# A change to a kernel

A Trainium2 kernel in raw Bass. Each change is traced through the code before it is run; then its result is given, and at the end why.

## The inputs

From the reference program:

~~~python
D_MODEL = 1024
BATCH = 1
SEQ = 256
DEPTH = 1
HEAD_DIM = 64
RWKV_HEADS = 8
RWKV_WIDTH = RWKV_HEADS * HEAD_DIM
ATT_HEADS = 8
ATT_WIDTH = ATT_HEADS * HEAD_DIM
IDX_HEADS = 8
IDX_DIM = 64
DECAY_RANK = 64
AAA_RANK = 64
GATE_RANK = 128
MAX_TOPK = 256
Q_BLOCK = 128
ROPE_THETA = 10000.0
D_FF = ((8 * D_MODEL // 3 + 255) // 256) * 256
NORM_EPS = 1e-6
LNX_EPS = 64e-5
RWKV_COLS = 3 * RWKV_WIDTH + DECAY_RANK + AAA_RANK + GATE_RANK
ATT_COLS = 3 * ATT_WIDTH
IDX_COLS = IDX_HEADS * IDX_DIM + IDX_DIM + IDX_HEADS
GATE_COLS = 2 * D_MODEL
IN_COLS = RWKV_COLS + ATT_COLS + IDX_COLS + GATE_COLS
GDN_HEADS = 8
GDN_DK = 128
GDN_DV = 128
GDN_CONV = 4
GDN_CHUNK = 64
DIL_PATTERN = ((128, 1), (512, 4), (2048, 16))
DIL_HEADS_PER_GROUP = 4
DIL_HD = 128
DIL_BLOCK = 128
N_EXPERTS = 64
TOP_K = 8
N_GROUPS = 8
TOPK_GROUPS = 4
D_EXPERT = 256
D_SHARED = 256
ROUTE_SCALE = 2.5
MOE_TOKEN_BLOCK = 512
EPS = 1e-6
GDN_QK_W = GDN_HEADS * GDN_DK
GDN_V_W = GDN_HEADS * GDN_DV
def setup_inputs(seed=0):
    out = dict(first_inputs(seed))
    for name, value in second_inputs(seed + 1).items():
        if name != "x":
            out[name + "_2"] = value
    return out
def setup_inputs(seed=0):
    import zlib
    import numpy as np
    out = dict(_drawn_inputs(seed))
    spreads = {}
    factors = {'k_k': 4.288,
     'lnx_b': 3.96,
     'g_mix_2': 2.706,
     'gdn_norm_g_2': 3.918,
     'dil_q_norm_g_2': 5.75,
     'dil_k_norm_g_2': 4.901}
    for name, (base, spread) in spreads.items():
        noise = np.random.default_rng([zlib.crc32(name.encode()), seed]).standard_normal(out[name].shape)
        drawn = base * np.exp(spread * noise) if base else spread * noise
        out[name] = __import__('jax').numpy.asarray(drawn.astype(out[name].dtype))
    for name, factor in factors.items():
        out[name] = (out[name] * factor).astype(out[name].dtype)
    return out
~~~

## The kernel

This version passes the check below. Parts that the changes do not touch are left out, as marked.

~~~python
from contextlib import ExitStack
import numpy as np
import concourse.bass as bass
from concourse import mybir
F32 = mybir.dt.float32
F32R = mybir.dt.float32r
ACT = mybir.ActivationFunctionType
ALU = mybir.AluOpType
AX = mybir.AxisListType
P = 128
D = 1024
S = 256
KD = D // P
TB = S // P
HEADS = 8
HD = 64
RW = HEADS * HD
RT = RW // P
DFF = 2816
TOPK = 64
NEG = -1.0e30
RWKV_COLS = 3 * RW + 64 + 64 + 128
ATT0 = RWKV_COLS
IDXQ0 = ATT0 + 3 * RW
IDXK0 = IDXQ0 + HEADS * HD
GATE0 = IDXK0 + HD + HEADS
# ... lines 27 to 32 stand in the diff
RING_PARTS = ((0, ASIDE_2, (0, 1, 2, 3, 4, 5), ()), (ASIDE_2, ASIDE_2 + ASIDES_2, (0, 1, 2, 5), (3, 4)),
              (ASIDE_2 + ASIDES_2, ASIDE_2 + ASIDES_2 + 10, (0, 1, 2, 3, 5, 4), ()))
GH = 8
DH = 12
GDN_COLS = 4 * GH * P
DIL0 = GDN_COLS + 2 * GH
GATE0_2 = DIL0 + 3 * DH * P
T_GQ, T_GK, T_GV, T_GZ, T_DQ, T_DK, T_DV, T_GATE2 = 0, 8, 16, 24, 32, 44, 56, 68
EXPERTS = 64
DE = 256
TOP_E = 8
GROUPS = 8
TOP_G = 4
ROUTE_SCALE = 2.5
CAP = 32
BLOCKS = EXPERTS + S * TOP_E // (CAP + 1)
EIGHTS = (BLOCKS + 7) // 8
HALVES = (BLOCKS + 3) // 4
PLACES = 8 * EIGHTS
SHARED_OUT_AT = range(12, 28, 2)
# ... lines 53 to 62 left out
def constants():
# ... lines 64 to 67 left out
    parts.append(("half_ident", sh == th))
    parts.append(("half_upper", np.concatenate([sh < th, sh <= th], 1)))
    parts.append(("before", np.tile((np.arange(8)[None, :] < np.arange(8)[:, None]).reshape(1, 64), (P, 1))))
    parts.append(("share", np.tile(BLOCKS * (np.arange(EXPERTS)[None, :] + 1) // EXPERTS, (P, 1))))
    parts.append(("pick", np.tile(np.arange(63)[None, :] == 31, (P, 1))))
    for level in range(6):
        half = 1 << level
        pair = (sh // (2 * half) == th // (2 * half)) & (sh // half % 2 == 0) & (th // half % 2 == 1)
        parts.append((f"half_level{level}", pair))
    parts.append(("half_causal", np.where(sh <= th, 0.0, NEG)))
    parts.append(("within", np.tile(np.arange(S)[None, :] % HD != 0, (P, 1))))
    parts.append(("head_ones", s // HD == t // HD))
# ... lines 80 to 82 left out
    for g, (window, step) in enumerate(((128, 1), (512, 4), (2048, 16))):
        gap = s - np.arange(-P, P)[None, :]
        ok = (gap >= 0) & (gap <= window) & (gap % step == 0)
        parts.append((f"dil{g}", np.where(ok, 0.0, NEG)))
    at = 0
# ... lines 88 to 90 left out
    return np.concatenate([a.astype(np.float32) for _, a in parts], 1)
GROUPS_OF_SIGNALS = {
    "pe_turned": [("norm1_turned", 1), ("normed_turned", 4), ("vectors_turned", 1), ("x_turned", 2), ("v_turned", 2), ("bk_turned", 4), ("att_v_turned", 2),
                  ("y_turned", 2), ("rows_turned", 1), ("gv_turned", 2), ("gk_turned", 2), ("d_v_turned", 2)],
    "pe_sums_of_squares": [("kk_summed", 1), ("square_sum_1", 1),
                           ("pair_out_made", 3), ("square_sum_3", 2), ("qk_row_sums", 1), ("head_sums", 1),
                           ],
    "act_squares": [("squares_act_0", 1), ("kk_squared", 1), ("y_squared", 2), ("squares_act_1", 4),
                    ("squares_act_3", 4), ("qk_squared", 4), ("head_squared", 3), ("squares_act_4", 4)],
    "act_roots": [("root_0", 1), ("kk_norm", 1), ("y_std", 2), ("root_1", 1), ("root_3", 2),
                  ("qk_root", 1), ("head_root", 1), ("root_4", 1)],
    "dve_variances": [("root_input", 1), ("variance_0", 1), ("y_var", 2), ("variance_1", 1), ("variance_3", 2),
                      ("qk_var", 1), ("head_var", 1), ("variance_4", 1)],
    "dve_logs": [("soft_abs", 1), ("soft_one", 1), ("kd_log", 1)],
    "act_exps": [("rate_exp", 1), ("soft_exp", 1), ("soft_ln", 1), ("kd_ready", 1)],
    "products_made": [("prods_made", 4), ("g_prods_made", 2)],
    "carried_made": [("x_made", 4), ("g_carried", 3)],
    "solution_made": [("sa_made", 4), ("g_solved", 4)],
    "solution_copied": [("sa_copied", 4), ("g_new_copied", 4)],
    "output_made": [("y_made", 4), ("g_out_made", 4)],
# ... lines 111 to 116 stand in the diff
    "exps_turned": [("probs_turned", 2), ("d_probs_turned", 8)],
    "exps_copied": [("probs_t_ready", 3), ("d_probs_t_ready", 8)],
    "mix_made": [("att_made", 2), ("d_mixed", 8)],
    "mix_normed": [("att_normed", 2), ("d_scaled", 2)],
    "mix_turned": [("att_turned", 2), ("d_turned", 2)],
    "mix_copied": [("y_att_copied", 2), ("y_dil_ready", 2)],
    "pe_before_blocks": [("experts_counted", 1), ("places_made", 1), ("u_turned", 2), ("rows_summed", 4)],
    "dve_milestones": [("norm1_ready", 1), ("one_less_ka_ready", 1), ("token_shifted", 1), ("kk_inverse", 1), ("kk_ready", 1), ("cum_ready", 2), ("bk_ready", 2), ("ar_ready", 1), ("bonus_ready", 1),
                       ("rates_summed", 1), ("qk_scaled", 1), ("keys_ready", 1), ("kq_decayed", 1), ("head_inverse", 1), ("router_scaled", 1), ("logits_copied", 1), ("divisor_made", 1), ("logits_ready", 1), ("divisor_copied", 1), ("first_pair_scaled", 1), ("experts_chosen", 1),
                       ("shared_hid_made", 1)],
    "pe_milestones": [("idx_multiplied", 3), ("kk_spread", 1), ("lora_out", 2), ("bonus_summed", 1), ("mods_turned", 1), ("ba_multiplied", 1), ("gc_all_spread", 1),
                      ("gc_spread", 2), ("shift_routed", 1), ("gain_spread", 1), ("h_turned", 4), ("routed", 1), ("logits_turned", 1), ("divisor_spread", 1)],
    "act_milestones": [("u_written", 1), ("idx_rows_copied", 1), ("kidx_ready", 1), ("bonus_scaled", 1), ("eg_ready", 1), ("decay_exp", 2), ("d_v_copied", 2), ("shift_copied", 1), ("gain_copied", 1), ("h_copied", 3), ("scores_ready", 1), ("last_h_copied", 1),
                       ("u_heads_made", 2), ("shared_silu_made", 1)],
    "pe_table": [("table_summed", 1), ("choices_turned", 1), ("table_spread", 1), ("weights_turned", 1), ("weights_spread", 1)],
    "dve_table": [("table_numbered", 1), ("choices_placed", 1), ("table_marked", 1), ("table_ready", 1), ("weights_ready", 1)],
}
IN_GROUP = {name: (group, sum(n for _, n in names[:i]))
            for group, names in GROUPS_OF_SIGNALS.items() for i, (name, _) in enumerate(names)}
class Chain:
# ... lines 137 to 142 left out
def build(nc, fp, out):
    ctx = ExitStack()
    with ctx:
# ... lines 146 to 153 left out
        def sig(name):
            name = IN_GROUP.get(name, (name, 0))[0]
            if name not in sems:
                sems[name] = ctx.enter_context(nc.semaphore(name))
            return sems[name]
        def reached(name, n):
            return sig(name), n + IN_GROUP.get(name, (name, 0))[1]
        ncst = fp["consts"].shape[1]
        cst = sb("cst", [P, ncst])
        ring, ring_r = sb_two("ring", [P, SLOTS, SLOT])
        h, h_r = sb_two("h", [P, KD, S])
        u, u_r = sb_two("u", [P, KD, S])
        proj, proj_r = sb_two("proj", [P, 84, S])
# ... lines 167 to 170 left out
        delta, delta_r = sb_two("delta", [P, KD, S])
        extra, extra_r = sb_two("extra", [P, KD, S])
        whole = ctx.enter_context(nc.sbuf_tensor("whole", [1, PLACES + EXPERTS], mybir.dt.int32))
# ... lines 174 to 200 left out
        def ring_places():
            places, loads, user = [], [0] * SLOTS, [None] * SLOTS
            for first, end, slots, heads in RING_PARTS:
                for n in range(first, end):
                    slot = slots[(n - first) % len(slots)]
                    loads[slot] += 1
                    places.append((slot, loads[slot], user[slot]))
# ... lines 208 to 244 left out
        class Split:
            def __init__(self, heads, xh, xl):
                self.heads, self.xh, self.xl = heads, xh, xl
            def head(self, act, at):
# ... lines 249 to 251 left out
                act.activation(self.heads[at.buffer], ring[:, at.slot, :], ACT.Copy).then_inc(hi_made, 1)
            def rest(self, dve, at):
                dve.wait_ge(hi_made, at.split + 1)
                dve.tensor_tensor(ring_r[:, at.slot, :], ring[:, at.slot, :], self.heads[at.buffer].bitcast(F32), ALU.subtract) \
# ... lines 256 to 268 left out
        def multiply_split(pe, sp_, at, products, halves=None):
# ... lines 270 to 303 left out
        def rows_by(hid, first, end):
            return [(kt * D + m * P, hid[kt], bank[m // 2][:, m % 2 * S:(m % 2 + 1) * S], first and kt == 0 and m % 2 == 0, end and kt == 1)
                    for kt in range(2) for m in range(KD)]
        def columns(w, width, base=0):
            return lambda at: w[:, bass.ds(at.c * width + base, width)].rearrange("(k p) n -> p k n", p=P)
        def rows(w, tiles):
            return lambda at: w[bass.ds(at.c * (tiles * P), tiles * P), :].rearrange("(k p) n -> p k n", p=P)
        def columns_of_pair(w, base):
            return lambda at: w[:, bass.ds(at.pair * CH + base, CH)].rearrange("(k p) n -> p k n", p=P)
        def load(sp, place, count, source, linear=True):
            def body(at):
# ... lines 315 to 319 left out
                sp.dma_start(ring[:, at.slot, :].rearrange("p (k n) -> p k n", k=src.shape[1]), src) \
# ... lines 321 to 334 left out
        class Aside:
# ... lines 336 to 342 left out
            def head(self, act, c):
                at = self.at(c)
                if self.first + c < ASIDES_2:
                    act.wait_ge(fill[at.slot], at.filled)
                    act.wait_ge(multiplied, at.n - (1 if self.first + c >= 2 else 2))
                    act.activation(self.heads(c), ring[:, at.slot, :], ACT.Copy).then_inc(hi_made, 1)
            def rest(self, dve, c):
                at = self.at(c)
                if self.first + c < ASIDES_2:
                    dve.wait_ge(hi_made, at.split + 1)
                    dve.tensor_tensor(ring_r[:, at.slot, :], ring[:, at.slot, :], self.heads(c).bitcast(F32), ALU.subtract) \
                       .then_inc(lo_ready, 1)
            def multiply(self, pe, count):
                for _ in range(count):
# ... lines 357 to 360 left out
                    if i == 0:
                        if self.first + c == 8:
                            pe.wait_ge(*reached("input_heads_moved", 16))
                        if self.first + c == 12:
                            pe.wait_ge(*reached("input_rests_moved", 16))
# ... lines 366 to 383 left out
        class FirstAside:
# ... lines 385 to 393 left out
            def modulate(self, pe, count):
                for _ in range(count):
# ... lines 396 to 402 left out
                    for c, at in chunks:
                        last = pe.matmul(mod_place(bank[6 if group == 1 else 7], c)[:, CH:2 * CH], c_act[:, k:k + 1], ring[:, at.slot, k * CH:(k + 1) * CH],
# ... lines 405 to 408 left out
            def copy_modulation(self, act, groups):
                while self.copied < MOD_GROUPS[groups]:
# ... lines 411 to 413 left out
                    act.activation(mod_place(delta, c)[:, group, :], mod_place(bank[6 if group == 1 else 7], c)[:, CH:2 * CH], ACT.Copy).then_inc(sig("mod_copied"), 1)
                    self.copied += 1
            def multiply(self, pe, count):
                for _ in range(count):
# ... lines 418 to 423 left out
                    last = pe.matmul(self.bank(c)[:, m * S:(m + 1) * S], ring[:, at.slot, k * CH + m * P:k * CH + (m + 1) * P],
# ... lines 425 to 645 left out
        def flat_of(ap):
            return ap.rearrange("p k t -> p (k t)")
# ... lines 648 to 658 left out
        g_prods = by_block(delta.rearrange("p k t -> p (k t)"))
# ... lines 660 to 683 left out
        d_max, d_sum = small[:, 80:88], small[:, 96:104]
        router = extra[:, 0:2, :].rearrange("p a n -> p (a n)").rearrange("p (k n) -> p k n", k=KD)
        router_b = work[:, 3, 768:768 + EXPERTS]
        router_scaled = extra[:, 2:4, :].rearrange("p a n -> p (a n)").rearrange("p (k n) -> p k n", k=KD)
        logits_e, shift_row = bank[1][:, S:S + TB * EXPERTS].rearrange("p (b n) -> p b n", b=TB), work[:, 3, 2 * EXPERTS:3 * EXPERTS]
        logit_rows, both_halves = extra[:, 5, :], extra[:, 4, 0:EXPERTS]
        token_squares, divisor_rows = small[:, 20:28].rearrange("p (b i) -> p b i", b=TB), bank[3][:, S:2 * S]
        places_e, counts_e, ends = bank[1][:, 0:2 * EXPERTS], bank[3][0:EXPERTS, 130:131], bank[3][0:EXPERTS, 192:192 + EXPERTS]
        sel_e, left_e, comb_e = (work[:, 3, (4 + 2 * i) * EXPERTS:(6 + 2 * i) * EXPERTS].rearrange("p (b n) -> p b n", b=TB) for i in range(3))
        sc_e = work[:, 3, 0:TB * EXPERTS].rearrange("p (b n) -> p b n", b=TB)
        best_e = work[:, 4, 0:128].rearrange("p (b g n) -> p b g n", b=TB, g=GROUPS)
        gs_e = work[:, 4, 128:144].rearrange("p (b g) -> p b g", b=TB)
        more_e, same_e = (work[:, 4, 256 + i * 128:384 + i * 128].rearrange("p (b g j) -> p b g j", b=TB, g=GROUPS) for i in range(2))
        rank_e, top_e = (work[:, 4, i:i + TB * GROUPS].rearrange("p (b g) -> p b g", b=TB) for i in (144, 160))
        sum_e = work[:, 4, 176:178]
        out_tok = work[:, 0:2, :]
        h_tok = delta.rearrange("p k t -> p (k t)").rearrange("p (b d) -> p b d", b=TB)
        gain_row = work[:, 9, :]
        chosen_e = work[:, 2, 768:768 + TB * EXPERTS].rearrange("p (b n) -> p b n", b=TB)
# ... lines 703 to 712 stand in the diff
        last_down = [flat_of(h[:, :, :]), flat_of(work[:, 0:2, :])]
        last_heads, last_rests = (flat_of(extra_r[:, 4 * i:4 * i + 4, :]) for i in range(2))
        def place_of_piece(e, kind):
            return 3 * e + (0, 1, 5)[kind]
        piece_order = sorted((place_of_piece(e, kind), e, kind) for e in range(EXPERTS) for kind in range(3))
        at_place = {at: (e, kind) for at, e, kind in piece_order}
        u_heads, u_rests = (t.rearrange("p k t -> p (k t)").rearrange("p (b k q) -> p b k q", b=TB, k=KD) for t in (extra_r[:, :, :], h_r[:, :, :]))
        in_blocks = [t.rearrange("p (k n) -> p k n", k=KD) for t in (flat_of(work[:, 0:2, :]), flat_of(u[:, :, :]))]
        out_heads, out_rests = flat_of(proj_r[:, 80:84, :]), work_r[:, 3, :]
        shared_silu, shared_hid = work[:, 5, 0:512], work[:, 6, 0:512]
        last_hid_turned = work[:, 5, 640:768]
        block_silu, block_hid = ([work[:, w, 512 + i * P:512 + (i + 1) * P] for i in range(2)] for w in (5, 6))
        hid_turned = work[:, 6, 768:1024].rearrange("p (i n) -> p i n", i=2)
        chosen = work_r[:, 7, 0:512].rearrange("p (b i n) -> p b i n", b=TB, i=8)
        weighted = work[:, 7, 512:1024].rearrange("p (b i n) -> p b i n", b=TB, i=8)
        back = [work_r[:, 8, i * 512:(i + 1) * 512] for i in range(2)]
        row_weight = [small[:, 200 + 2 * i:202 + 2 * i] for i in range(2)]
        by_expert = lambda at, n: work[0:EXPERTS, 4, at:at + n]
        rows_e, more_n, least_n = by_expert(0, 512), by_expert(512, 9), by_expert(522, 9)
# ... lines 732 to 735 left out
        pieces_of, ends_of = whole[:, 0:PLACES], whole[:, PLACES:PLACES + EXPERTS]
# ... lines 737 to 775 left out
        class Out:
            def __init__(self, name, heads, first, second, sources, gate, merged_before):
                self.before = INPUTS_BEFORE[name]
                self.pieces = sources
# ... lines 780 to 786 left out
        def act_out(act, place, o, chunks, early=0, gates=False, finished=None, followed=True, behind=None):
# ... lines 788 to 794 left out
            for i, src in list(enumerate(o.pieces))[early:]:
# ... lines 796 to 818 left out
        def dve_out(dve, place, o, chunks, first_gated, write, early=0, gates=False, finished=None, behind=None):
# ... lines 820 to 822 left out
            for i, src in list(enumerate(o.pieces))[early:]:
# ... lines 824 to 897 left out
        class Half:
            def __init__(self, n):
                self.n, self.q, self.half, self.odd = n, n // 2, n % 2, n // 2 % 2
                self.pairs = min(4, BLOCKS - 4 * n) // 2
# ... lines 902 to 906 left out
        def row_to_all(pe, dst, rows_, i, k, first=True):
# ... lines 908 to 945 left out
        mod_rows = delta[0:97, :, :]
# ... lines 947 to 949 left out
        normf_squared, h_scale = small[:, 192:200], delta[:, 0, :]
# ... lines 951 to 970 left out
        split_in = Split([flat_of(proj_r[:, 46 + 8 * i:54 + 8 * i, :]) for i in range(2)],
                         [proj_r[:, 62 + 4 * i:66 + 4 * i, :] for i in range(2)], [proj_r[:, 70 + 4 * i:74 + 4 * i, :] for i in range(2)])
        split_free = Split([flat_of(proj_r[:, 8 * i:8 + 8 * i, :]) for i in range(2)],
                           [proj_r[:, 16 + 4 * i:20 + 4 * i, :] for i in range(2)], [proj_r[:, 24 + 4 * i:28 + 4 * i, :] for i in range(2)])
        split_in_2 = Split([flat_of(proj_r[:, 52 + 8 * i:60 + 8 * i, :]) for i in range(2)],
                           [proj_r[:, 68 + 4 * i:72 + 4 * i, :] for i in range(2)], [proj_r[:, 76 + 4 * i:80 + 4 * i, :] for i in range(2)])
        split_first_2 = Split([flat_of(proj_r[:, 16:24, :])] * 2, split_in_2.xh, split_in_2.xl)
# ... lines 978 to 986 left out
        heads_2 = [flat_of(proj_r[:, t:t + 8, :]) for t in (0, 36)]
# ... lines 988 to 997 left out
        def _(sp):
# ... lines 999 to 1051 left out
                load(sp, place, count, columns(fp["w_in_2"][0], CH, first * CH))
            load(sp, place, 14, columns(fp["w_in_2"][0], CH, DIL0))
            sp.wait_ge(over, 4 * 4)
            sp.dma_start(u_r[:, :, :].bitcast(F32), proj_r[:, 68:76, :].bitcast(F32)).then_inc(sig("input_heads_moved"), 16)
            load(sp, place, 8, columns(fp["w_in_2"][0], CH, DIL0 + 14 * CH))
            sp.wait_ge(over, 4 * 5)
            sp.dma_start(delta_r[:, :, :].bitcast(F32), proj_r[:, 76:84, :].bitcast(F32)).then_inc(sig("input_rests_moved"), 16)
            load(sp, place, 4, columns(fp["w_in_2"][0], CH, DIL0 + 22 * CH))
            sp.wait_ge(over, 4 * 6)
            sp.dma_start(router, fp["w_router_2"][0].rearrange("(k p) n -> p k n", p=P)).then_inc(sig("router_loaded"), 16)
            sp.dma_start(router_b, fp["router_bias_2"].to_broadcast([P, EXPERTS])).then_inc(sig("router_loaded"), 16)
            load(sp, place, 4, columns(fp["w_up_gdn_2"][0], CH))
            load(sp, place, 2, columns(fp["w_up_dil_2"][0], 512))
            load(sp, place, 4, columns(fp["w_out_2"][0], CH))
            def rows_of(dst, k):
                return dst.rearrange("p (k n) -> p k n", k=k)
            sp.wait_ge(multiplied, place.n - 5)
            sp.dma_start(rows_of(shared_into[0], KD), fp["w_sh_gate_2"][0].rearrange("(k p) n -> p k n", p=P)).then_inc(sig("shared_gate_loaded"), 16)
            sp.wait_ge(multiplied, place.n - 4)
            sp.dma_start(rows_of(shared_into[1], KD), fp["w_sh_up_2"][0].rearrange("(k p) n -> p k n", p=P)).then_inc(sig("shared_up_loaded"), 16)
# ... lines 1072 to 1081 stand in the diff
                    if kind_before < 2:
# ... lines 1083 to 1095 stand in the diff
                sp.dma_start(out[0, b * P:(b + 1) * P, at], out_tok[:, b, at]).then_inc(sig("out_written"), 16)
            sp.wait_ge(*reached("out_written", 64))
        @block.gpsimd
        def _(pool):
            st = Stages(pool)
            pool.memset(mod_rows, 0.0)
            pool.wait_ge(*reached("consts_loaded", 16))
            link = Chain(pool, sig("pool_chain"))
            def rope(first, end, exchanged):
                for t, turned, tmp in ROPES[first:end]:
                    pool.tensor_tensor(tmp, t, spread(const("cos"), t.shape[1]), ALU.mult)
                pool.wait_ge(*reached("halves_exchanged", exchanged * 16))
                for t, turned, tmp in ROPES[first:end]:
                    ins = pool.tensor_tensor(turned, turned, spread(const("signed_sin"), t.shape[1]), ALU.mult)
                link(ins)
                for t, turned, tmp in ROPES[first:end]:
                    ins = pool.tensor_tensor(t, tmp, turned, ALU.add)
                ins.then_inc(sig("roped"), 1)
            pool.wait_ge(*reached("kidx_ready", 1))
            pool.wait_ge(evacuated, 2 + 2)
            rope(0, 2, 8)
            st.end()
            st.end()
            def between_masks(lv):
                if lv == 3:
                    pool.wait_ge(*reached("bonus_scaled", 1))
                    pool.tensor_tensor(bonus, bonus, proj[:, T_R:T_R + RT, :], ALU.mult).then_inc(sig("bonus_terms"), 1)
            rwkv_solver.pool(pool, between_masks)
            st.end()
            pool.drain().then_inc(sig("hid_split"), 3)
            for i in range(DFF // CH):
                pool.wait_ge(*reached("pair_evacuated", 2 * (i + 3)))
                pool_split(pool, *(flat_of(ap) for ap in (ffn_tmp[(i + 2) % 3], ffn_h[:, 2 * i:2 * i + 2, :], ffn_l[:, 2 * i:2 * i + 2, :])))
            st.end()
            g_solver.pool(pool, lambda lv: None)
            for c in range(1, CHUNKS - 1):
                pool.wait_ge(*reached("g_state_ready", c))
                pool.tensor_tensor(g_decayed, g_state, chunk_decay[:, c - 1, :].rearrange("p (h o) -> p h o", o=1).to_broadcast([P, GH, P]), ALU.mult).then_inc(sig("g_state_decayed"), 1)
            st.end()
            st.end()
            st.end()
            pool.wait_ge(*reached("divisor_copied", 1))
# ... lines 1138 to 1153 stand in the diff
            st = Stages(act)
            place = Stream()
            act.drain().then_inc(evacuated, 2)
            act.wait_ge(*reached("root_input", 1))
            act.activation(small[:, 250:251], small[:, 251:252], ACT.Sqrt)
            act.wait_ge(*reached("x_loaded", 48))
            for b in range(TB):
                ins = act.activation(work[:, 6 + b, :], x_tok[:, b, :], ACT.Square, accum_out=token_sums[:, b:b + 1])
            ins.then_inc(sig("squares_act_0"), 1)
            act.wait_ge(*reached("variance_0", 1))
            act.activation(token_sums, token_sums, ACT.Sqrt).then_inc(sig("root_0"), 1)
            split_in.head(act, Chunk(place, 0, 0, None))
            act.wait_ge(*reached("norm1_ready", 1))
            for i in range(4):
                act.wait_ge(*reached("normed_turned", i + 1))
                for k in (2 * i, 2 * i + 1):
                    ins = act.activation(split_in.tiles(k)[0], turned_tile(k), ACT.Copy, scale=v("norm1_g", k))
                ins.then_inc(sig("input_heads"), 1)
            for k in range(KD):
                if k % 2 == 0:
# ... lines 1174 to 1342 left out
            act.activation(split_first_2.heads[0], ring[:, first.slot, :], ACT.Copy).then_inc(hi_made, 1)
# ... lines 1344 to 1362 left out
            copy_to = lambda base, func: lambda c, src: act.activation(proj[:, bass.ds(c * 2 + base, 2), :], src, func)
# ... lines 1364 to 1466 left out
            for i, (b, slot_) in enumerate(dil_items):
# ... lines 1468 to 1484 left out
                if i in INPUTS_AT_TURNED:
                    act.activation(out_2.first.xh[i - 5], out_2.pieces[i - 5], ACT.Copy).then_inc(sig("input_heads"), 1)
# ... lines 1487 to 1494 left out
            def copy_of_pair(i):
                return act.activation(h_tok[:, :, i * S:(i + 1) * S], turned_pair(i), ACT.Copy)
# ... lines 1497 to 1527 left out
            def first_into(k_half, kind):
                if k_half == 0:
                    act.wait_ge(*reached(f"piece_loaded_{kind}", 16))
                return act.activation(into_copy[k_half][0][:, kind * D:(kind + 1) * D], pieces[:, 1 + kind, k_half * D:(k_half + 1) * D], ACT.Copy)
# ... lines 1532 to 1539 left out
            copy_of_pair(3).then_inc(sig("last_h_copied"), 1)
# ... lines 1541 to 1551 left out
            def out_heads_of(half):
                part = half.part
                act.wait_ge(*reached("back_ready", 2 * (half.q + 1)))
                act.wait_ge(*reached("blocks_out_made", half.n + 1))
                act.activation(out_heads[part], psum[part, 6:8, :].rearrange("p b n -> p (b n)"), ACT.Copy,
                               scale=row_weight[half.odd][part, half.half:half.half + 1]).then_inc(sig("out_heads_made"), 1)
            def copy_filled(half, step):
                if half.fills:
                    act.wait_ge(*reached("blocks_filled", half.q * 4 + (5 + step)))
                    act.activation(flat_pair(in_blocks[1 - half.odd][:, 2 * step:2 * step + 2, :]), bank[4], ACT.Copy).then_inc(sig("blocks_copied_in"), 1)
            def silu_of(half, i):
                m = 2 * half.n + i
                act.wait_ge(*reached("block_into_made", 2 * m + 2))
                act.activation(block_silu[i], hid_bank(half)[:, 0:P], ACT.Silu).then_inc(sig("block_silu_made"), 1)
            def down_of_block(half, j, part):
                b = 4 * half.n + j
                if part == 0:
                    if half.n:
                        act.wait_ge(*reached("blocks_out_made", half.n))
                    piece = act.value_load(pieces_of[:, b:b + 1], min_val=1, max_val=3 * EXPERTS)
# ... lines 1572 to 1578 stand in the diff
                    ins.then_inc(sig("down_copied"), 1)
            down_from = []
            act.wait_ge(*reached("table_ready", 1))
            for half in halves_of_blocks:
                if half.n == 0:
                    act.wait_ge(*reached("piece_loaded_5", 16))
                    act.activation(down_copy[0][:, 0:D], pieces[:, 6, 0:D], ACT.Copy)
                    act.activation(down_copy[0][:, D:2 * D], pieces[:, 6, D:2 * D], ACT.Copy).then_inc(sig("down_copied"), 1)
                silu_of(half, 0)
                if half.n == 0:
                    act.wait_ge(*reached("weights_turned", 1))
                    act.activation(rows_e[:, S:2 * S], bank[1][0:EXPERTS, S:2 * S], ACT.Copy).then_inc(sig("table_copied"), 1)
                    act.wait_ge(*reached("shared_gate_made", 1))
                    act.activation(shared_silu, bank[0], ACT.Silu).then_inc(sig("shared_silu_made"), 1)
                    down_of_block(half, 1, 0)
                    down_of_block(half, 1, 1)
                if half.pairs == 1:
                    act.wait_ge(*reached("block_hid_turned", half.n + 1))
                    act.activation(last_hid_turned, hid_bank(half)[:, 0:P], ACT.Copy).then_inc(sig("block_hid_copied"), 1)
                    out_heads_of(halves_of_blocks[half.n - 1])
# ... lines 1599 to 1627 left out
        def _(dve):
# ... lines 1629 to 1635 left out
            dve.tensor_scalar(token_sums, token_sums, 1.0 / D, 1e-6, ALU.mult, ALU.add).then_inc(sig("variance_0"), 1)
# ... lines 1637 to 1852 left out
            dve.tensor_scalar(rs[:, :], bank[7][:, 0:S], 1.0 / D, 1e-6, ALU.mult, ALU.add).then_inc(sig("variance_1"), 1)
# ... lines 1854 to 1891 left out
            dve.tensor_scalar(rs[:, :], bank[6][:, 0:S], 1.0 / D, 1e-12, ALU.mult, ALU.add).then_inc(sig("variance_3"), 1)
# ... lines 1893 to 1906 left out
            dve.tensor_scalar(h_scale, bank[7][:, 0:S], 1.0 / D, 1e-6, ALU.mult, ALU.add).then_inc(sig("variance_3"), 1)
# ... lines 1908 to 2027 left out
            for i, (b, slot_) in enumerate(dil_items):
# ... lines 2029 to 2042 left out
                if i == 7:
                    for half in range(2):
                        out_2.first.input_rest(dve, half, out_2.before + half, out_2.pieces[half])
# ... lines 2046 to 2084 left out
            dve.tensor_scalar(divisor, divisor, 1.0 / D, 1e-6, ALU.mult, ALU.add).then_inc(sig("variance_4"), 1)
# ... lines 2086 to 2109 left out
            link(dve.tensor_tensor(same_e, same_e, const("before").rearrange("p (o g j) -> p o g j", o=1, g=GROUPS).to_broadcast([P, TB, GROUPS, GROUPS]), ALU.mult))
# ... lines 2111 to 2129 left out
            dve.tensor_scalar(spare_e, ends[:, EXPERTS - 1:EXPERTS], -1.0, float(BLOCKS), ALU.mult, ALU.add)
# ... lines 2131 to 2133 left out
            dve.tensor_copy(ends_of, ends_row[0:1])
# ... lines 2135 to 2159 left out
                eight_of = lambda t: t[:, :, q * 8:q * 8 + 8].rearrange("p b (i o) -> p b i o", o=1).to_broadcast([P, TB, 8, CAP])
                dve.wait_ge(*reached("blocks_chosen", q + 1))
                dve.tensor_tensor(weighted, chosen.bitcast(F32), eight_of(weight_at), ALU.mult).then_inc(sig("blocks_weighted"), 1)
            def way_back(q, odd):
                dve.wait_ge(*reached("back_turned", q + 1))
                dve.tensor_scalar(back[odd], bank[4], 0.0, None, ALU.is_gt).then_inc(sig("back_ready"), 1)
                dve.tensor_reduce(row_weight[odd], bank[4].rearrange("p (j n) -> p j n", j=2), AX.X, ALU.add).then_inc(sig("back_ready"), 1)
            def out_rests_of(half):
                part = half.part
                dve.wait_ge(*reached("out_heads_made", half.n + 1))
                dve.scalar_tensor_tensor(out=out_rests[part], in0=psum[part, 6:8, :].rearrange("p b n -> p (b n)"),
                                         scalar=row_weight[half.odd][part, half.half:half.half + 1],
                                         in1=out_heads[part].bitcast(F32), op0=ALU.mult, op1=ALU.subtract).then_inc(sig("out_rests_made"), 1)
            def piece_of(b):
                return dve.value_load(pieces_of[:, b:b + 1], min_val=1, max_val=3 * EXPERTS)
            def copy_into(m, k_half, j, piece):
                if m and j == 0:
                    dve.wait_ge(*reached("block_into_made", 2 * m - 1 + k_half))
                if k_half == 0:
                    dve.wait_ge(sig("pieces_in"), piece + 1)
# ... lines 2180 to 2193 stand in the diff
                copy_into(0, k_half, 1, by_block[1])
            link(dve.tensor_reduce(sum_e, comb_e, AX.X, ALU.add))
            link(dve.reciprocal(sum_e, sum_e))
            for b in range(TB):
                ins = dve.tensor_scalar(comb_e[:, b, :], comb_e[:, b, :], sum_e[:, b:b + 1], ROUTE_SCALE, ALU.mult, ALU.mult)
            ins.then_inc(sig("weights_ready"), 1)
            for half in halves_of_blocks:
                if half.pairs == 2:
                    by_block = [piece_of(4 * half.n + 2 + j) for j in range(2)]
                    for j in range(2):
                        copy_into(2 * half.n + 1, 0, j, by_block[j])
                if half.pairs == 1:
                    last_pieces = [piece_of(4 * half.n + j) for j in range(2)]
                    down_of_last(0, last_pieces[0])
                hid_of(half, 0)
                if half.pairs == 2:
                    for j in range(2):
                        copy_into(2 * half.n + 1, 1, j, by_block[j])
                if half.n == 0:
                    dve.wait_ge(*reached("weights_spread", 1))
                    dve.tensor_copy(weight_at.rearrange("p b n -> p (b n)"), bank[3][:, TB * PLACES:2 * TB * PLACES]).then_inc(sig("weights_copied"), 1)
                    dve.wait_ge(*reached("weights_copied", 1))
# ... lines 2216 to 2228 left out
                    hid_of(half, 1)
                if half.n + 1 < HALVES:
                    copy_into(2 * half.n + 2, 0, 1, by_block[1])
                    for j in range(2):
                        copy_into(2 * half.n + 2, 1, j, by_block[j])
                if half.n == 0:
                    dve.wait_ge(*reached("shared_silu_made", 1))
                    dve.wait_ge(*reached("shared_up_made", 1))
                    dve.tensor_tensor(shared_hid, shared_silu, bank[2], ALU.mult).then_inc(sig("shared_hid_made"), 1)
            last = halves_of_blocks[-1]
            for n in range(2):
                dve.wait_ge(*reached("last_heads_made", n + 1))
                dve.scalar_tensor_tensor(out=last_rests[last.part, n * 512:(n + 1) * 512], in0=bank[4 + n][last.part],
                                         scalar=row_weight[last.odd][last.part, last.half:last.half + 1],
                                         in1=last_heads[last.part, n * 512:(n + 1) * 512].bitcast(F32), op0=ALU.mult, op1=ALU.subtract).then_inc(sig("last_rests_made"), 1)
            for n in range(2):
                for b in range(TB):
                    at = slice(n * 512, n * 512 + 512)
                    dve.wait_ge(*reached("rows_summed", 2 * n + b + 1))
# ... lines 2248 to 2254 stand in the diff
            st = Stages(pe)
            place = Stream()
            pe.wait_ge(*reached("x_loaded", 48))
            stage = work[:, 2, :]
            pe.transpose(bank[2][:, 0:KD], stage[0:KD, 0:P], ident[0:KD, 0:KD]).then_inc(sig("norm1_turned"), 1)
            for i in range(4):
                pe.wait_ge(*reached("x_scaled", 1 + i // 2))
                for k in (2 * i, 2 * i + 1):
                    for b in range(TB):
                        last = pe.transpose(turned_tile(k)[:, b * P:(b + 1) * P], x_normed[:, b, k * P:(k + 1) * P], ident)
                last.then_inc(sig("normed_turned"), 1)
            pe.wait_ge(*reached("vectors_loaded", 16 * (len(VROWS) + 1)))
            for n, at, o in ((VA, 0, 0), (VB, P, VA), (VC, 2 * P, VA + VB)):
                last = pe.transpose(bank[1][:, o:o + n], stage[0:n, at:at + P], ident[0:n, 0:n])
            last.then_inc(sig("vectors_turned"), 1)
            at = Chunk(place, 0, 0, None)
            pe.wait_ge(evacuated, at.linear + 1)
            pe.wait_ge(hi_made, at.split + 1)
            pe.wait_ge(lo_ready, at.split + 1)
# ... lines 2274 to 2825 left out
            def shared_products():
                for piece in range(2):
                    pe.wait_ge(*reached(("shared_gate_loaded", "shared_up_loaded")[piece], 16))
                    for k in range(KD):
                        if piece == 0 and k % 2 == 0:
                            pe.wait_ge(*reached("u_pair_ready", k // 2 + 1))
                        for m in range(2):
                            last = pe.matmul(bank[2 * piece][:, m * S:(m + 1) * S], shared_into[piece][:, k * DE + m * P:k * DE + (m + 1) * P], u[:, k, :],
                                             start=(m == 0 and k == 0), stop=(k == KD - 1), skip_group_check=True)
                            if (m, k) == (1, KD - 1):
                                last.then_inc(sig(("shared_gate_made", "shared_up_made")[piece]), 1)
# ... lines 2837 to 2853 left out
            def turn_u(b):
                if b == 0:
                    pe.wait_ge(*reached("last_h_copied", 1))
# ... lines 2857 to 2886 left out
            def shared_out(i):
# ... lines 2888 to 2890 left out
                pe.matmul(bank[2 * b + n], shared_hid[:, f * S + b * P:f * S + (b + 1) * P], shared_down[:, f * D + n * 512:f * D + (n + 1) * 512],
                          start=False, stop=False, skip_group_check=True)
            pe.wait_ge(*reached("u_rests_made", TB))
            def fill_blocks(step, dst):
                for kk in range(2):
                    for i, (piece, b) in enumerate(((u_heads, 0), (u_rests, 0), (u_heads, 1), (u_rests, 1))):
                        last = pe.matmul(dst[:, kk * S:(kk + 1) * S], piece[:, b, 2 * step + kk, :], chosen[:, b].rearrange("p i n -> p (i n)"),
# ... lines 2898 to 2906 left out
            def into_pair(half, i):
# ... lines 2908 to 2912 left out
                for k in range(KD):
                    if k % (KD // 2) == 0:
                        if m == 0:
                            pe.wait_ge(*reached("first_into_copied", 1 + k // (KD // 2)))
                        pe.wait_ge(*reached("into_copied", 4 * m + 2 + 2 * (k // (KD // 2))))
# ... lines 2918 to 2926 left out
            def out_of(half, columns=range(2)):
# ... lines 2928 to 2931 left out
                for n in columns:
                    for f in range(2):
                        for j in range(2 * half.pairs):
                            at = f * D + n * 512
# ... lines 2936 to 2939 left out
            def out_of_last():
                pe.wait_ge(*reached("block_hid_copied", HALVES))
                pe.wait_ge(*reached("last_down_copied", 2))
                for n in range(2):
                    for f in range(2):
                        for j in range(2):
                            at = f * D + n * 512
                            last = pe.matmul(bank[4 + n][CAP * j:CAP * (j + 1)], last_hid_turned[:, (2 * j + f) * CAP:(2 * j + f + 1) * CAP],
                                             last_down[j][:, at:at + 512], start=(f == 0), stop=(f == 1))
                    last.then_inc(sig("last_out_made"), 1)
            def give_back_last(half):
                rows_ = back[half.odd][half.part, half.half * S:(half.half + 1) * S]
                for n in range(2):
                    pe.wait_ge(*reached("last_rests_made", n + 1))
                    for b in range(TB):
                        for j, piece in enumerate((last_heads, last_rests)):
                            last = pe.matmul(bank[2 * b + n], rows_[:, b * P:(b + 1) * P], piece[half.part, n * 512:(n + 1) * 512], start=False, stop=(j == 1),
                                             skip_group_check=True)
                        last.then_inc(sig("rows_summed"), 1)
            def give_back(half, blocks=range(TB)):
# ... lines 2960 to 2963 left out
                for b in blocks:
                    for n in range(2):
                        for j, piece in enumerate((out_heads, out_rests)):
                            pe.matmul(bank[2 * b + n], rows_[:, b * P:(b + 1) * P], piece[half.part, n * 512:(n + 1) * 512],
# ... lines 2968 to 3020 left out
def kernel(**inputs):
# ... lines 3022 to 3027 left out
    out = nc.dram_tensor("out", (1, S, D), F32, kind="ExternalOutput").ap()
# ... lines 3029 to 3031 left out
~~~

## The check

Each version is built for the chip and then run in the instruction-level simulator with its race detector on. The run must end, and the outputs must be finite and agree with the reference within bounds. A version can fail by a data race, a semaphore race, a deadlock, NaN or inf, wrong values, a read of memory that it has not written, or a refusal by the build. The simulator fills memory that was never written with NaN and refuses most reads of bytes that still belong to an earlier tile.

## Change 1, to the kernel above

~~~diff
--- before.py
+++ after.py
@@ -27,6 +27,7 @@
 T_R, T_K, T_V, T_WA, T_G = 0, 4, 8, 12, 13
 T_Q, T_AK, T_AV, T_QI, T_GATE = 14, 18, 22, 26, 30
 SLOTS = 6
+PIECES = 9
 SLOT = 2048
 CH = 256
 ASIDE_2, ASIDES_2 = 114, 16
@@ -111,6 +112,7 @@
     "output_copied": [("y_copied", 4), ("g_out_copied", 4)],
     "state_multiplied": [("state_made", 3), ("g_state_made", 3)],
     "state_written": [("state_ready", 3), ("g_state_ready", 3)],
+    "tiles_moved": [("input_heads_moved", 16), ("input_rests_moved", 16), ("h_kept", 32), ("h_returned", 32)],
     "logits_made": [("att_scored", 2), ("d_scored", 8)],
     "maximum_ready": [("row_max", 2), ("d_max_ready", 8)],
     "exps_made": [("probs_made", 16), ("d_probs_made", 8)],
@@ -703,10 +705,11 @@
         place_at, weight_at = (work[:, 2, i * TB * PLACES:(i + 1) * TB * PLACES].rearrange("p (b n) -> p b n", b=TB) for i in range(2))
         up_to = work[:, 2, 512:640]
         numbers = work[:, 2, 640:768]
-        pieces = proj[:, 0:64, :].rearrange("p (r k) n -> p r (k n)", r=8)
+        pieces = proj[:, 0:8 * PIECES, :].rearrange("p (r k) n -> p r (k n)", r=PIECES)
         shared_into = [ring[:, j, :] for j in (5, 4)]
         shared_down = cst[:, CONST["half_level0"][0]:CONST["half_level0"][0] + 2 * D]
-        into_slots = [ring[:, 1, :], ring[:, 2, :], ring[:, 3, :], flat_of(proj[:, 64:72, :])]
+        into_slots = [ring[:, 1, :], ring[:, 2, :], ring[:, 3, :], flat_of(delta[:, :, :])]
+        h_back = pieces[:, (3 * EXPERTS + 1) % PIECES, :].rearrange("p (b d) -> p b d", b=TB)
         into_copy = [[into_slots[2 * half + j] for j in range(2)] for half in range(2)]
         into_at = [[t.rearrange("p (s k n) -> p s k n", s=2, k=KD // 2) for t in half] for half in into_copy]
         down_copy = [flat_of(proj[:, 72:80, :])] + shared_into + [ring[:, 0, :]]
@@ -1072,10 +1075,16 @@
             sp.wait_ge(multiplied, place.n - 3)
             sp.dma_start(rows_of(shared_down, 2), fp["w_sh_down_2"][0].rearrange("(k p) n -> p k n", p=P)).then_inc(sig("shared_down_loaded"), 16)
             sp.wait_ge(multiplied, place.n)
+            def spill_h_tok():
+                sp.wait_ge(*reached("last_h_copied", 1))
+                for b in range(TB):
+                    sp.dma_start(out[0, b * P:(b + 1) * P], h_tok[:, b, :]).then_inc(sig("h_kept"), 16)
             for at, e, kind in piece_order:
-                if at - 8 in at_place:
-                    last, kind_before = at_place[at - 8]
-                    if at == 8:
+                if at == 5:
+                    spill_h_tok()
+                if at - PIECES in at_place:
+                    last, kind_before = at_place[at - PIECES]
+                    if at == PIECES:
                         sp.wait_ge(*reached("table_ready", 1))
                         sp.wait_ge(*reached("first_into_copied", 2))
                     ended = sp.value_load(ends_of[:, last:last + 1], min_val=1, max_val=BLOCKS)
@@ -1083,13 +1092,19 @@
                         sp.wait_ge(*reached("into_copied", ended * 2 + (ended & 1)))
                     else:
                         sp.wait_ge(*reached("down_copied", ended))
-                dst = pieces[:, (at + 1) % 8, :]
+                dst = pieces[:, (at + 1) % PIECES, :]
                 if kind < 2:
                     src = fp[("w_exp_gate_2", "w_exp_up_2")[kind]][0, e].rearrange("(p k) n -> p (k n)", p=P)
                 else:
                     src = fp["w_exp_down_2"][0, e].rearrange("(f p) n -> p f n", p=P)
                     dst = dst.rearrange("p (f n) -> p f n", f=2)
-                sp.dma_start(dst, src).then_inc(sig(f"piece_loaded_{at % 8}"), 16)
+                sp.dma_start(dst, src).then_inc(sig(f"piece_loaded_{at % PIECES}"), 16)
+            sp.wait_ge(*reached("h_kept", 32))
+            last = EXPERTS - PIECES // 3
+            ended = sp.value_load(ends_of[:, last:last + 1], min_val=1, max_val=BLOCKS)
+            sp.wait_ge(*reached("into_copied", ended * 2 + (ended & 1)))
+            for b in range(TB):
+                sp.dma_start(h_back[:, b, :], out[0, b * P:(b + 1) * P]).then_inc(sig("h_returned"), 16)
             for b, n in ((0, 0), (1, 0), (1, 1), (0, 1)):
                 at = slice(n * 512, n * 512 + 512)
                 sp.wait_ge(*reached(f"out_ready_{b}_{n}", 1))
@@ -1138,16 +1153,17 @@
             for i in range(1, 4):
                 pair = slice(2 * i, 2 * i + 2)
                 pool.tensor_tensor(u[:, pair, :], h[:, pair, :], spread(rs[:, :], 2), ALU.mult).then_inc(sig("pair_scaled"), 1)
-            loads_before = [0] * 8
+            loads_before = [0] * PIECES
             places_passed = 0
             for at, e, kind in piece_order:
-                loads_before[at % 8] += 1
-                pool.wait_ge(*reached(f"piece_loaded_{at % 8}", 16 * loads_before[at % 8]))
+                loads_before[at % PIECES] += 1
+                pool.wait_ge(*reached(f"piece_loaded_{at % PIECES}", 16 * loads_before[at % PIECES]))
                 pool.drain().then_inc(sig("pieces_in"), at + 1 - places_passed)
                 places_passed = at + 1
             for b in range(TB):
                 pool.wait_ge(*reached("moe_scaled", b + 1))
-                pool.tensor_tensor(out_tok[:, b, 0:512], out_tok[:, b, 0:512], h_tok[:, b, 0:512], ALU.add).then_inc(sig(f"out_ready_{b}_0"), 1)
+                pool.wait_ge(*reached("h_returned", 32))
+                pool.tensor_tensor(out_tok[:, b, 0:512], out_tok[:, b, 0:512], h_back[:, b, 0:512], ALU.add).then_inc(sig(f"out_ready_{b}_0"), 1)
             st.end()
         @block.scalar
         def _(act):
@@ -1572,7 +1588,7 @@
                     if half.n == 0 and j in (1, 2):
                         act.wait_ge(*reached(("shared_gate_made", "shared_up_made")[j - 1], 1))
                     act.wait_ge(sig("pieces_in"), piece + 5)
-                    down_from.append(pieces[:, bass.ds((piece + 5) & 7, 1), :])
+                    down_from.append(pieces[:, bass.ds((piece + 5) % PIECES, 1), :])
                 at = slice(part * D, (part + 1) * D)
                 ins = act.activation(down_copy[j][:, at], down_from[-1][:, :, at].rearrange("p o n -> p (o n)"), ACT.Copy)
                 if part:
@@ -2180,14 +2196,14 @@
                 of_half = slice(k_half * D, (k_half + 1) * D)
                 for kind in range(2):
                     ins = dve.tensor_copy(into_copy[k_half][j][:, kind * D:(kind + 1) * D],
-                                          pieces[:, bass.ds((piece + kind) & 7, 1), of_half].rearrange("p o n -> p (o n)"))
+                                          pieces[:, bass.ds((piece + kind) % PIECES, 1), of_half].rearrange("p o n -> p (o n)"))
                 ins.then_inc(sig("into_copied"), 1 if m else 2)
             def hid_of(half, i):
                 dve.wait_ge(*reached("block_silu_made", 2 * half.n + i + 1))
                 dve.tensor_tensor(block_hid[i], block_silu[i], hid_bank(half)[:, P:2 * P], ALU.mult).then_inc(sig("block_hid_made"), 1)
             def down_of_last(j, piece):
                 dve.wait_ge(sig("pieces_in"), piece + 5)
-                dve.tensor_copy(last_down[j], pieces[:, bass.ds((piece + 5) & 7, 1), :].rearrange("p o n -> p (o n)")).then_inc(sig("last_down_copied"), 1)
+                dve.tensor_copy(last_down[j], pieces[:, bass.ds((piece + 5) % PIECES, 1), :].rearrange("p o n -> p (o n)")).then_inc(sig("last_down_copied"), 1)
             choose(0)
             by_block = [None, piece_of(1)]
             for k_half in range(2):
@@ -2248,7 +2264,8 @@
                     dve.tensor_tensor(out_tok[:, b, at], bank[2 * b + n], gain_row[:, at], ALU.mult).then_inc(sig("moe_scaled"), 1)
             for b in (1, 0):
                 dve.wait_ge(*reached("moe_scaled", 3 + b))
-                dve.tensor_tensor(out_tok[:, b, 512:D], out_tok[:, b, 512:D], h_tok[:, b, 512:D], ALU.add).then_inc(sig(f"out_ready_{b}_1"), 1)
+                dve.wait_ge(*reached("h_returned", 32))
+                dve.tensor_tensor(out_tok[:, b, 512:D], out_tok[:, b, 512:D], h_back[:, b, 512:D], ALU.add).then_inc(sig(f"out_ready_{b}_1"), 1)
             st.end()
         @block.tensor
         def _(pe):
~~~

### Trace

**Step 1. The hunks in order.**
- A constant `PIECES = 9` is added. A group `tiles_moved` puts `input_heads_moved` (16), `input_rests_moved` (16), `h_kept` (32) and `h_returned` (32) on one semaphore.
- `pieces` grows from `proj` tiles 0:64 (8 slots) to 0:72 (9 slots).
- `into_slots[3]` moves from `proj[:, 64:72, :]` to all of `delta`. `h_back` is piece slot 193 % 9 = 4.
- SP spills `h_tok` (which is `delta`) to `out` before place 5, runs the piece ring modulo 9, and then loads `h_back` from `out`.
- Pool counts loads modulo 9, waits for `h_returned`, and adds `h_back`.
- ACT and DVE index `pieces` with `% PIECES`. The final DVE adds read `h_back` after `h_returned`.

**Step 2. Semaphore values of the group.** The offsets are 0, 16, 32 and 64. The waits are therefore heads 16, rests 32, `h_kept` 64 and `h_returned` 96. The Trainium skill's page on DMA warns that two DMAs in flight on one semaphore can meet an intermediate wait with mixed increments. Could the rests DMA feed the heads wait? SP issues heads after `over` 16 and rests after `over` 20. PE waits for heads at aside 8 and for rests at aside 12. The stage holding aside 8 is in lines left out. Whether aside 8 falls in the stage that `over` 20 closes is not proven. The later values are cleaner: `h_kept` is a full total over both spill DMAs, and `h_returned` increments are issued only after SP has passed 64. The semaphore count is level: two names merge into one and `piece_loaded_8` is added.

**Step 3. The ring.** Places are 3e, 3e+1 and 3e+5, so the order begins 0, 1, 3, 4, 5, 6, 7, 8, 9. Slots are 1, 2, 4, 5, 6, 7, 8, 0, 1. Place 9 (expert 3, gate) replaces place 0 (expert 0, gate), and `at - 9` always names the same kind three experts back. Place 11 goes to slot 3; place 2 does not exist, so slot 3 is unused and needs no reuse wait. In the middle, place 95 (expert 30, down) replaces place 86 (expert 27, down) and waits for `down_copied`. The last place, 194 (expert 63, down), replaces 185 (expert 60, down). The consumers agree: `piece` is 3e+1, gate is slot `piece`, up is `piece + 1`, down is `piece + 5`, all modulo 9. `pieces_in` reaches `at + 1`, so `piece + 1` = 3e+2 covers the up load and `piece + 5` = 3e+6 covers the down load. ACT's fixed slots 1, 2 and 6 with `piece_loaded_0`, `_1` and `_5` still match.

**Step 4. Is slot 8 free at its first load?** Place 7 writes `proj` 64:72, which formerly held gates and input pieces. SP has passed `multiplied, place.n`, and now also `last_h_copied`. The output products consumed those gated inputs, and the turned h follows them. The exact last reader is in lines left out; the printed waits point to a closed case.

**Step 5. Is `h_back` free?** Slot 4 serves places congruent to 3 modulo 9. Place 192 would belong to expert 64, so the last occupant is 183, expert 61's gate. SP reads `ends_of` at 64 - 3 = 61 and waits for `into_copied` `ended * 2 + (ended & 1)`. For an odd `ended` of 5, the pair's order (half 0 of both blocks, then half 1 of the first) puts the needed increment at 11, which the formula gives. `out` is overwritten only after `out_ready_*`, which follows `h_returned`. The return path is ordered.

**Step 6. Can the new waits block forever?** SP waits for `last_h_copied` before place 5. ACT's printed waits for `first_into` need only places 0 and 1, which are already issued; the down copy that needs place 5 comes after ACT's increment. The deeper ring only loosens the other waits.

**Step 7. The register expression.** `(piece + 5) % PIECES` replaces `& 7`. The value stays within 0 to 8, inside nine slots. Whether the builder accepts a modulus by 9 is not stated in the Trainium skill; no printed line decides it.

**Step 8. Who protects `delta` while it is being spilled?** The spill reads it:
`sp.dma_start(out[0, b * P:(b + 1) * P], h_tok[:, b, :]).then_inc(sig("h_kept"), 16)`.
The first write of the new slot is DVE's `copy_into(0, 1, 1, by_block[1])`, into `into_copy[1][1]`, now `delta`. Its guards are as follows:
- For m = 0, `if m and j == 0` is skipped.
- At `k_half == 0` DVE waited for `pieces_in >= piece + 1`. If block 1 belongs to expert 0 this is 2 (places 0 and 1); if to expert 1 it is 5 (places 0, 1, 3, 4).

All those loads are issued before the spill, which comes at place 5. Even completions in queue order would therefore not cover the spill. If block 1 belonged to expert 2, the wait would be 8 and cover loads 5 to 7, issued after it.

**Step 9. Does another path reach `h_kept`?** The name is new, so no left-out line can wait for it. Its only printed wait is `sp.wait_ge(*reached("h_kept", 32))`, after all pieces are issued. The wait at place 9 is for `table_ready` and `first_into_copied`, neither of which comes from the spill. `last_h_copied` orders ACT's write before the DMA's read, but says nothing about the read's end. In its piece loop Pool waits only for `piece_loaded_*`. DVE's write of `delta` and the spill's read are therefore unordered.

**Step 10. How large is the gap in time?** The expert table is built between `last_h_copied` and the copy, so the 1 MiB spill has probably finished by then. Values would probably be right, and a check comparing only actual overlap would stay quiet. A race detector that follows semaphores would see a read and a write of the same bytes with no edge between them.

**Step 11. Weighing.** Ring indices, counts and the return of h hold in the printed lines. The heads/rests sharing and the modulus are smaller unknowns. The missing edge from `h_kept` to DVE's first write of `delta` is present on every schedule. The forecast is a data race between the spill DMA's read of `delta` and `copy_into(0, 1, 1, ...)`.

Verdict before the run: it fails with a data race (chance of passing: 24 in 100).

### Result

The version failed with a data race.

~~~text
RaceCondition: Single-core race (core 0)
WRITE(delta) without proper synchronization with prior op READ(delta) that updates tiles_moved to 48, but this WRITE only waited on tiles_moved >= 32. The prior op is SDMA packets on HWDGE queue of SP (qSPDynamicHW) engines 0,1,2,3,4,5,6,7,8,9,10,11,12,13,14,15 (#196 on engine 0).
Prior Instruction I-523 :  SP DMACopy wait:S[act_milestones]>=16 out=[dt.float32@out_set:[[1024, 128], [1, 1024]]] in=[dt.float32@delta_set:[[2048, 128], [1, 1024]]] queue=qSPDynamicHW mode=Copy oob_is_err=True cce_op=AluOpType.bypass single_packet=False ant_dge_precooked=True  update:S[tiles_moved]+=16
Current Instruction I-10234 : DVE TensorCopy out=[dt.float32@delta_set:[[2048, 128], [1, 1024]]] in=[dt.float32@proj_set:R[DVE_tmp_10239][[21504, 128], [1, 1024]]] 
~~~

## Trying a fix

Steps 8 and 9 found it: I-523, the spill's first half, raises `tiles_moved` to 48; I-10234 is DVE's copy into `delta`, ordered only after 32. DVE must wait for `h_kept`, 64 on the shared semaphore, before `copy_into(0, 1, 1, ...)`; its later writes of `delta` follow in order.

~~~diff
--- before.py
+++ after.py
@@ -2208,4 +2208,6 @@
             by_block = [None, piece_of(1)]
             for k_half in range(2):
+                if k_half == 1:
+                    dve.wait_ge(*reached("h_kept", 32))
                 copy_into(0, k_half, 1, by_block[1])
             link(dve.tensor_reduce(sum_e, comb_e, AX.X, ALU.add))
~~~

The wait resolves to 64, the full total of both spill DMAs, so both reads of `delta` end before its first overwrite. SP issues the spill after `last_h_copied` and before any wait on block copies, so no printed cycle arises. The `h_returned` increments come only after SP has itself passed 64. A hidden risk is another fault in slot 8 or `h_back`, perhaps with a reader in left-out lines; the printed orders make this unlikely. Chance of passing: 86 in 100.

The patched version passed the check.

The passing run confirms the cause and the wait; the patched version was not run on a chip. The patch cures the fault. DVE's half-1 copies for block 1, and what follows on its queue, can no longer overlap the spill, while the half-0 copies still can. The spill, the nine slots and the return of h all stay. The printed lines show no other place to mend.

## Why change 1 failed

A compute engine may overwrite a buffer that a DMA reads only once that read is known to have ended; the Trainium skill's page on DMA makes the DMA's full completion count the proof that a transfer has ended. Before the change no spill existed and the block copies that now go to `delta` went to `proj[:, 64:72, :]`, so h stayed in `delta` until the final adds.

A chip could give wrong values too: a late spill could store weights in place of h. Whether timing would ever allow that was not run.

The trace in hindsight. Step 8 decided it, with step 9 showing that the only printed wait on `h_kept` sits on SP after all pieces are issued. The build accepted the modulus by 9 that step 7 left open, as the failing version reached the race detector. The shared semaphore of step 2 and the slot reuse of step 4 rested on left-out lines. The patched version keeps both, so the check accepts them, which proves nothing for the chip.

To carry over. When a buffer is reused after a DMA spills it, look for a wait on the spill's full completion count that orders the first overwrite, on the engine that overwrites the buffer or on one that it waits for, not only on the queue that later loads the data back.
